# A change to a kernel

A Trainium2 kernel in raw Bass. Each change is traced through the code before it is run; then its result is given, and at the end why.

## The inputs

From the reference program:

~~~python
D_MODEL = 1024
BATCH = 1
SEQ = 512
DEPTH = 2
GRID_W = 64
CTX_LEN = 256
N_EVEN = (DEPTH + 1) // 2
N_ODD = DEPTH // 2
RMS_EPS = 1e-6
POOL_WIDTH = D_MODEL // 2
POOL_WINDOWS = (2, 4, 8, 16)
POOL_GROUP = POOL_WIDTH // len(POOL_WINDOWS)
HG_WIDTH = D_MODEL // 2
HG_HEAD_DIM = 128
HG_HEADS = HG_WIDTH // HG_HEAD_DIM
HG_CHUNK = 64
AB_IN = POOL_WIDTH + 5 * HG_WIDTH
AB_MIX = POOL_WIDTH + HG_WIDTH
ATT_HEAD_DIM = 128
ATT_HEADS = D_MODEL // ATT_HEAD_DIM
ATT_KV_HEADS = 2
ATT_GROUP = ATT_HEADS // ATT_KV_HEADS
ATT_IN = (ATT_HEADS + 2 * ATT_KV_HEADS) * ATT_HEAD_DIM
Q_BLOCK = 128
ROPE_THETA = 10000.0
FFN_HIDDEN = ((8 * D_MODEL + 3 * 256 - 1) // (3 * 256)) * 256
F32 = jnp.float32
N_A_LAYERS = DEPTH // 2
N_B_LAYERS = DEPTH - N_A_LAYERS
GATED_NORM_EPS = 1e-5
SSM_EXPAND = 2
SSM_D_INNER = SSM_EXPAND * D_MODEL
SSM_HEAD_DIM = 64
SSM_N_HEADS = SSM_D_INNER // SSM_HEAD_DIM
SSM_N_GROUPS = 8
SSM_D_STATE = 128
SSM_CONV = 4
SSM_CHUNK = 128
FFN_DIM = 2816
def setup_inputs(seed=0):
    out = dict(first_inputs(seed))
    for name, value in second_inputs(seed + 1).items():
        if name != "x":
            out[name + "_2"] = value
    return out
def setup_inputs(seed=0):
    import zlib
    import numpy as np
    out = dict(_drawn_inputs(seed))
    spreads = {}
    factors = {'norm_g': 2.796,
     'hg_lower': 8.0,
     'hg_onorm_g': 8.0,
     'att_qnorm_g': 8.0,
     'att_knorm_g': 8.0,
     'a_norm_2': 4.427,
     'ssm_conv_b_2': 4.906,
     'ssm_d_2': 200.0,
     'ssm_norm_2': 6.759,
     'kv_norm_2': 8.0,
     'b_norm_2': 8.0,
     'ffn_norm_2': 6.104}
    for name, (base, spread) in spreads.items():
        noise = np.random.default_rng([zlib.crc32(name.encode()), seed]).standard_normal(out[name].shape)
        drawn = base * np.exp(spread * noise) if base else spread * noise
        out[name] = __import__('jax').numpy.asarray(drawn.astype(out[name].dtype))
    for name, factor in factors.items():
        out[name] = (out[name] * factor).astype(out[name].dtype)
    return out
~~~

## The kernel

This version passes the check below. Parts that the changes do not touch are left out, as marked.

~~~python
import numpy as np
import concourse.bass as bass
from concourse import mybir
from contextlib import ExitStack
P = 128
D = 1024
ND = D // P
TL, TC = 512, 256
TA = TL + TC
HID = 2816
NH = HID // P
EPS = 1e-6
GEPS = 1e-5
RAW, SPL = 4, 2
KC = 11
NBANK = 4
# ... lines 17 to 21 left out
NG = 8
NSH = 32
SCALE = float(P) ** -0.5
# ... lines 25 to 27 left out
for _name, _w in (("ada_b", 96), ("norm_g", 64), ("pool_scale", 4), ("hg_lower", 16), ("onorm", 1), ("qn", 1), ("kn", 1),
                  ("a_norm", 8), ("conv_w", 128), ("conv_b", 32), ("ssm_norm", 16), ("d_skip", 16), ("kv_norm", 8),
                  ("b_norm", 8), ("ffn_norm", 16), ("ffn_conv", 264), ("final_norm", 8), ("dt_bias", 1), ("a_log", 1), ("c", 16)):
    VEC[_name] = (_n, _w)
    _n += _w
# ... lines 33 to 39 stand in the diff
NCST = _n
STOP = None
LN_EXP = "natural_log_exp_and_others"
def upto(taken, n, seed=0):
    return taken[0], taken[1] + n + seed
class Counts:
    def __init__(self, make):
        self.make, self.sems, self.at = make, {}, {}
# ... lines 48 to 53 left out
def build(nc, xT, ctxT, cvec, vecs, cst, ada0n, ada0, ada1, w_ab_in, w_ab_out, w_pool, w_f0u, w_f0d, w_att_in, w_att_out,
# ... lines 55 to 58 left out
    with ctx:
# ... lines 60 to 69 left out
        K = 1024
# ... lines 71 to 81 left out
        ones = seq("ones", [P, P])
        ident = seq("ident", [P, P])
# ... lines 84 to 86 left out
        epsv = seq("epsv", [P, 4])
# ... lines 88 to 93 left out
        ps = [two[i // 2][:, 512 * (i % 2):512 * (i % 2) + 512] for i in range(8)]
        def V(name, i=0, n=1):
            a, w = VEC[name]
            return vec[:, a + i:a + i + n]
# ... lines 98 to 100 left out
        def arena(name, shape, off, dt=f32):
            return at(name, shape, A0 + off, dt)
# ... lines 103 to 112 left out
        cnt = Counts(lambda n: ctx.enter_context(nc.semaphore(n)))
# ... lines 114 to 117 left out
        mm_free = cnt.take("mm_free", 0)[0]
        const_in = cnt.take("const_in", 0)[0]
        phase_in = cnt.take("phase_in", 0)[0]
        waited = cnt.take("waited", 0)[0]
        act_step = cnt.take("act_step", 0)[0]
        dve_step = cnt.take("dve_step", 0)[0]
        steps = {"act": 0, "dve": 0}
        def astep(ins):
            steps["act"] += 1
            ins.then_inc(act_step, 1)
            nc.scalar.wait_ge(act_step, steps["act"])
# ... lines 129 to 133 left out
        def sig(eng, ins, taken, n=1):
            sent[taken] = sent.get(taken, 0) + n
            ins.then_inc(taken[0], n)
            eng.wait_ge(*upto(taken, sent[taken]))
# ... lines 138 to 140 left out
            def __init__(self):
                phases.append(self)
            def sp(self, sp): pass
            def pool(self, pool): pass
            def act(self, act): pass
            def dve(self, dve): pass
            def pe(self, pe): pass
        def loaded(n_dmas):
            progress["phase_in"] += n_dmas
            return 16 * progress["phase_in"]
# ... lines 151 to 153 left out
        class Side:
            def sp(self, sp, i, j): pass
            def act_first(self, act): pass
            def dve_first(self, dve): pass
            def act(self, act, i, q): pass
            def dve(self, dve, i, q): pass
            def pe(self, pe, i, n): pass
        class Gemm(Phase):
# ... lines 162 to 187 left out
            def sp(self, sp):
                def turn(i, a):
# ... lines 190 to 197 left out
            def pool(self, pool):
                def turn(i, a):
# ... lines 200 to 215 left out
            def pe(self, pe):
# ... lines 217 to 220 left out
                def first_pair():
                    pe.wait_ge(split_done, RAW + self.chunk0 + SPL)
                    lat = (self.rhs, lambda n: ps[self.bank(n)][:, 0:self.t])
# ... lines 224 to 236 left out
                def turn(i, a):
# ... lines 238 to 299 left out
            def all_read(self):
# ... lines 301 to 403 left out
            def __init__(self, t=TL, acc=None, bufs=None, bank=6, name="sq", between=()):
                self.n, self.bank, self.between = t, bank, between
                self.acc, self.bufs = wk[0] if acc is None else acc, wk[2:4] if bufs is None else bufs
                self.sq_ready, self.sq_added, self.sq_summed = cnt.take(f"{name}_ready", ND), cnt.take(f"{name}_added", ND - 2), cnt.take(f"{name}_summed", 1)
                self.done = upto(self.sq_summed, 1)
# ... lines 409 to 412 left out
            def act(self, act, t, src):
                if t >= 3:
                    act.wait_ge(*upto(self.sq_added, t - 2))
                nc.scalar.activation(self.buf(t), src, ACT.Square, scale=1.0 / 32).then_inc(self.sq_ready[0], 1)
# ... lines 417 to 430 left out
            def __init__(self):
                self.sum = SquareSum()
                self.rstd_ready = cnt.take("rstd_ready", 1)
                self.done = upto(self.rstd_ready, 1)
# ... lines 435 to 438 left out
            def act(self, g, act, t):
                if t == 0:
                    nc.scalar.preload_act_table_set(LN_EXP)
                act.wait_ge(*g.tile_read(t))
                self.sum.act(act, t, x[:, t])
            def pe(self, pe, t):
                self.sum.pe(pe, t)
# ... lines 446 to 479 left out
            def pe(self, pe, t):
                if t < ND - 1:
                    self.sum.pe(pe, t)
# ... lines 483 to 501 left out
            def pe(self, pe, t):
                self.sum.pe(pe, t)
# ... lines 504 to 532 left out
            def __init__(self, gain, next_gain):
                super().__init__(gain)
                self.next_gain = next_gain
                self.hi, self.lo = cnt.take("h_hi_ready", ND), cnt.take("h_lo_ready", ND)
# ... lines 537 to 573 left out
            def __init__(self, gain):
                super().__init__(gain)
                self.csum = SquareSum(TC, csq[2], csq, 7, "csq")
                self.c_rstd = cnt.take("c_rstd", 1)
# ... lines 578 to 588 left out
            def pe(self, pe, t):
                self.sum.pe(pe, t)
                self.csum.pe(pe, t)
# ... lines 592 to 596 left out
            def __init__(self, dst, t, r=None):
                self.dst, self.t, self.sum = dst, t, SquareSum(t)
                self.r = (rstd if r is None else r)[:, 0:t]
                self.rstd_ready = cnt.take("rstd_ready", 1)
                self.done = upto(self.rstd_ready, 1)
# ... lines 602 to 609 left out
            def pe(self, pe, t):
                self.sum.pe(pe, t)
# ... lines 612 to 638 left out
            def pe(self, pe):
                for k in range(self.nt):
                    pe.wait_ge(self.sq_ready[0], self.sq_ready[1] + k + 1)
                    nc.tensor.matmul(ps[6][:, 0:self.t], ones[:], self.bufs[k % 2][:, 0:self.t], start=k == 0,
                                     stop=k == self.nt - 1).then_inc(self.sq_summed[0], 1)
        class Apply(Phase):
# ... lines 645 to 653 left out
            def dve(self, dve):
# ... lines 655 to 657 left out
                for k in range(self.nt + 1):
# ... lines 659 to 661 left out
                    if k >= 1:
# ... lines 663 to 665 left out
                        if self.shift:
                            ins = nc.vector.scalar_tensor_tensor(self.lo(q), src, self.shift(q), hi, ALU.add, ALU.subtract)
# ... lines 668 to 670 left out
            def act(self, act):
                for k in range(self.nt):
                    act.wait_ge(self.scaled[0], self.scaled[1] + k + 1)
                    bias = self.shift(k) if self.shift else 0.0
                    sig(nc.scalar, nc.scalar.activation(self.hi(k), wk[k % 2][:, 0:self.t], ACT.Identity, bias=bias), self.hi_ready)
        class Residual(Phase):
            def __init__(self, xt, yt, nt, t, gain, rms, gate=None):
                super().__init__()
                self.x, self.y, self.nt, self.t, self.gain, self.rms, self.gate = xt, yt, nt, t, gain, rms, gate
                self.scaled, self.added = cnt.take("y_scaled", nt), cnt.take("x_added", nt)
# ... lines 681 to 699 left out
            def __init__(self, name, off):
                self.raw = [arena(f"{name}_raw{i}", [P, D], off + 4 * K * i) for i in range(2)]
                self.c = arena(f"{name}_c", [P, 2, D], off + 8 * K)
                self.junk = [arena(f"{name}_junk{i}", [P, D], off + (16 + 4 * i) * K) for i in range(2)]
        class AdaC(Phase):
            def __init__(self, bufs, gate):
                super().__init__()
                self.bufs, self.gate = bufs, gate
                self.c_in, self.c_ready = cnt.take("c_in", 32), cnt.take("c_ready", 1)
            def sp(self, sp):
                if self.gate:
                    sp.wait_ge(*self.gate)
                for v in range(2):
                    sp.dma_start(self.bufs.c[:, v], cvec[v:v + 1, :].to_broadcast([P, D])).then_inc(self.c_in[0], 16)
            def act(self, act):
                act.wait_ge(*upto(self.c_in, 32))
                sig(nc.scalar, nc.scalar.activation(self.bufs.c[:, :], self.bufs.c[:, :], ACT.Silu), self.c_ready)
# ... lines 717 to 719 left out
            def __init__(self, w, layer, bufs):
                self.w, self.layer, self.bufs, self.m0, self.col = w, layer, bufs, 32 * layer, 16 - 16 * layer
# ... lines 722 to 731 left out
            def __init__(self, rows, first, per, until):
                self.rows, self.first, self.per, self.until = rows, first, per, until
            def sp(self, sp, i, a, j):
                pair = RAW * i + j - 3
                if 0 <= pair < RAW * self.until:
                    for q in range(2):
                        self.rows.load(sp, self.first + 2 * pair + q, q)
# ... lines 739 to 888 left out
            def pe(self, pe, i, n):
                if (i, n) == (7, 1):
                    pe.wait_ge(*upto(self.folded, ND))
                    nc.tensor.matmul(ps[6][:], ones[:], self.acc, start=True, stop=True).then_inc(self.sum[0], 1)
# ... lines 893 to 1027 left out
        LAT, CTX = slice(TC, TA), slice(0, TC)
# ... lines 1029 to 1050 left out
            def __init__(self):
                super().__init__()
                self.val = loaded(2)
                self.diff, self.lb = cnt.take("lb_diff", 1), cnt.take("lb_ready", 1)
# ... lines 1055 to 1063 left out
            def act(self, act):
                act.wait_ge(self.diff[0], self.diff[1] + 1)
                sig(nc.scalar, nc.scalar.activation(lbv, small[:, 24:32], ACT.Sigmoid), self.lb)
        class Windows:
            def __init__(self, edges):
                self.edges = edges
                self.ready = cnt.take("pool_y", 4)
# ... lines 1071 to 1105 left out
        class Hgrn(Phase):
# ... lines 1107 to 1136 left out
            def chunks(self, *use):
                return self.slot(*use)[:, 0:TA].rearrange("p (c t) -> p c t", c=NCH)
# ... lines 1139 to 1154 left out
            def order(self, d):
                return [1, 0, 5, 4, 3, 2] if d else list(range(NCH))
            def sp(self, sp):
                sp.wait_ge(*upto(self.windows.ready, 4))
                sp.dma_start(p_w[:, :, :], w_pool).then_inc(phase_in, 16)
# ... lines 1160 to 1258 left out
            def act(self, act):
# ... lines 1260 to 1277 left out
                for h in range(HEADS + 1):
# ... lines 1279 to 1299 left out
                    if t >= 0:
                        act.wait_ge(*self.ready("sum", t))
                        sig(nc.scalar, nc.scalar.activation(sq, self.slot("sum", t)[:, 0:TA], ACT.Ln, scale=1.0 / P, bias=epsv[:, 0:1]), self.sum_read)
                        nc.scalar.activation(sq, sq, ACT.Exp, scale=-0.5).then_inc(self.rstd[0], 1)
# ... lines 1304 to 1309 left out
            def dve(self, dve):
# ... lines 1311 to 1335 left out
                def mask(h, l):
# ... lines 1337 to 1339 left out
                    nc.vector.copy_predicated(hg_a[h % 2][:, :, :], m, self.chunks("level", h, l)).then_inc(self.masked[0], 1)
                dve.wait_ge(*self.gate)
                queries(0)
                dve.wait_ge(phase_in, self.windows.edges)
# ... lines 1344 to 1393 left out
        def y_evac(dst, cdst=None):
            def act(g, act, i, a):
                for n in range(g.per):
# ... lines 1397 to 1402 left out
                    ins.then_inc(mm_free, 1)
            return act
        class Swiglu:
            def __init__(self, t, hi_buf, lo_buf):
                self.t, self.hi_buf, self.lo_buf = t, hi_buf, lo_buf
                self.silu, self.gated, self.hi = cnt.take("silu_ready", NH), cnt.take("swiglu_gated", NH), cnt.take("hid_hi_ready", NH)
# ... lines 1409 to 1421 left out
            def dve(self, g, dve, i, a):
                for q in range(2):
                    val = g.out(2 * q + 1)
                    dve.wait_ge(chunk_done, g.tile(i, 2 * q + 1))
                    dve.wait_ge(self.silu[0], self.silu[1] + 2 * i + q + 1)
                    nc.vector.tensor_tensor(val, wk[q][:, 0:self.t], val, ALU.mult).then_inc(self.gated[0], 1)
                    dve.wait_ge(self.hi[0], self.hi[1] + 2 * i + q + 1)
# ... lines 1429 to 1502 stand in the diff
                self.gate, self.val = gate, loaded(2)
            def sp(self, sp):
                sp.wait_ge(*self.gate)
                for name, dst in (("cos2", r2_cos), ("sin2", r2_sin)):
                    a, w = CST[name]
                    sp.dma_start(dst[:], cst[0:32, a:a + w]).then_inc(phase_in, 16)
        class RopeEvac:
# ... lines 1510 to 1513 left out
                self.swapped, self.turned, self.roped = cnt.take("rope_swapped", tiles), cnt.take("rope_parts", 2 * tiles), cnt.take("roped", tiles)
            def act(self, g, act, i, a):
                for n in range(4):
                    g.side.act(act, i, n)
                    if 4 * a + n < self.tiles:
                        act.wait_ge(self.roped[0], self.roped[1] + 4 * i + n + 1)
# ... lines 1520 to 1524 left out
                    nc.scalar.copy(dst, src).then_inc(mm_free, 1)
            def dve(self, g, dve, i, a):
                if a == 0:
                    dve.wait_ge(phase_in, self.val)
                    dve.wait_ge(*self.tail.done)
                for n in range(4):
# ... lines 1531 to 1534 left out
                    if 4 * a + n < self.tiles:
                        v, w, t = g.out(n)[0:32], ps[6 + n % 2][0:32, :], wk[2 + n % 2][0:32, :]
                        dve.wait_ge(self.scaled[0], self.scaled[1] + m + 1)
                        nc.vector.stream_shuffle(w, v, SWAP).then_inc(self.swapped[0], 1)
                        dve.wait_ge(self.swapped[0], self.swapped[1] + m + 1)
# ... lines 1540 to 1542 left out
                        nc.vector.tensor_tensor(v, v, t, ALU.add).then_inc(self.roped[0], 1)
        class NextGain(Side):
            def __init__(self, gain):
                self.gain, self.free = gain, cnt.take("h_free", ND - 1)
                self.scaled, self.hi, self.lo = cnt.take("x_scaled", ND), cnt.take("h_hi_ready", ND), cnt.take("h_lo_ready", ND)
# ... lines 1548 to 1560 left out
            def dve(self, dve, i, n):
                if (i, n) != (2, 3):
                    return
                for k in range(ND):
# ... lines 1565 to 1577 stand in the diff
                        pe.wait_ge(*upto(self.copied, i - 1))
                    for j, (src, _) in enumerate(g):
                        last = nc.tensor.transpose(ps[6 + i % 2][:, j * P:(j + 1) * P], src, ident[:])
                    last.then_inc(self.turned[0], 1)
            def act(self, act):
                for i, g in enumerate(self.groups):
                    act.wait_ge(*upto(self.turned, i + 1))
                    for j, (_, dst) in enumerate(g):
                        ins = nc.scalar.copy(dst, ps[6 + i % 2][:, j * P:(j + 1) * P])
                    sig(nc.scalar, ins, self.copied)
# ... lines 1588 to 1596 stand in the diff
                self.pt, self.pt_copied = cnt.take("pt_in_ps", 2 * n), cnt.take("pt_copied", 2 * n)
                self.pv, self.hi, self.lo = cnt.take("pv_in_ps", h), cnt.take("att_hi", h), cnt.take("att_lo", h)
                self.done = upto(self.lo, h)
# ... lines 1600 to 1602 left out
            def pe(self, pe):
# ... lines 1604 to 1610 left out
                def turned(u):
                    pe.wait_ge(*upto(self.p_normed, u + 1))
                    for g in range(2):
                        if u >= 1:
                            pe.wait_ge(*upto(self.pt_copied, 2 * u + g - 1))
                        for c in range(4 * g, 4 if g == 0 else 6):
                            last = nc.tensor.transpose(ps[4 + g][:, c % 4 * P:(c % 4 + 1) * P], s_buf[u % 4][:, c * P:(c + 1) * P], ident[:])
# ... lines 1618 to 1623 stand in the diff
                    for c in ((0, 1), (2,), (3, 4), (5,))[quarter]:
# ... lines 1625 to 1636 stand in the diff
                for u in range(self.n + 7):
                    if 0 <= u - 1 < self.n:
                        m = u - 1
# ... lines 1640 to 1647 left out
                    if u >= 10 and (u - 10) % 4 == 0:
                        h = (u - 10) // 4
                        dve.wait_ge(*upto(self.hi, h + 1))
                        nc.vector.tensor_tensor(self.heads[h]["lo"], ps[6 + h % 2][:], self.heads[h]["hi"].bitcast(f32), ALU.subtract).then_inc(self.lo[0], 1)
            def act(self, act):
                for u in range(self.n + 6):
# ... lines 1654 to 1669 left out
                    if u >= 9 and (u - 9) % 4 == 0:
                        h = (u - 9) // 4
                        act.wait_ge(*upto(self.pv, h + 1))
                        nc.scalar.copy(self.heads[h]["hi"], ps[6 + h % 2][:]).then_inc(self.hi[0], 1)
# ... lines 1674 to 1687 left out
        class Dilated(Phase):
# ... lines 1689 to 1705 left out
            def sp(self, sp):
                sp.wait_ge(*self.early)
                for name, dst in (("band", d_band), ("dilated", d_mask)):
                    a, w = CST[name]
                    sp.dma_start(dst[:], cst[:, a:a + w]).then_inc(phase_in, 16)
# ... lines 1711 to 1809 left out
            def act(self, act):
# ... lines 1811 to 1815 left out
                for u in range(16 + 5):
# ... lines 1817 to 1830 left out
                    if u < 16:
# ... lines 1832 to 1835 left out
                        for n in range(4):
                            ins = nc.scalar.activation(d_p[u % 4][:, 256 * n:256 * n + 256], two[u % 2][:, 256 * n:256 * n + 256], ACT.Exp,
                                                       bias=self.col(u, "neg")[:, n:n + 1], scale=SCALE, accum_out=self.col(u, "sum")[:, n:n + 1])
# ... lines 1839 to 1852 left out
        class SsmConv:
            def __init__(self, tail):
                self.tail, self.scaled = tail, cnt.take("scaled", 48)
                self.first, self.tap, self.out = cnt.take("conv_first", 32), cnt.take("conv_tap", 2 * 32), cnt.take("conv_out", 32)
# ... lines 1857 to 1869 left out
            def dve(self, g, dve, i, a):
                if a == 0:
                    dve.wait_ge(*self.tail.done)
                for n in range(4):
# ... lines 1874 to 1881 left out
                    for e, j in enumerate((2, 1, 0)):
# ... lines 1883 to 1885 left out
                        ins = nc.vector.scalar_tensor_tensor(acc[:, back:TL], g.out(n)[:, 0:TL - back], w, acc[:, back:TL], ALU.mult, ALU.add)
# ... lines 1887 to 1911 left out
        class DtSide(Side):
# ... lines 1913 to 1942 left out
            def act(self, act, i, n):
# ... lines 1944 to 1946 left out
                bias = vec[0:NSH, a:a + 1]
# ... lines 1948 to 1974 left out
            def dve(self, dve, i, n):
# ... lines 1976 to 1978 left out
                bias = vec[0:NSH, a:a + 1]
# ... lines 1980 to 2021 left out
        class Ssd(Phase):
# ... lines 2023 to 2043 left out
            def pe(self, pe):
# ... lines 2045 to 2052 left out
                def head(g):
                    _, b, cc = tiles(g)
# ... lines 2055 to 2107 left out
                for g in range(NG):
                    _, b, cc = tiles(g)
# ... lines 2110 to 2192 left out
            def dve(self, dve):
# ... lines 2194 to 2215 left out
                def tokens(g):
# ... lines 2217 to 2229 left out
                for g in range(NG):
# ... lines 2231 to 2249 left out
                    for k in range(4):
                        for t in range(2):
                            x_, e = zx[:, 16 + 2 * g + t], s_e[t][:]
                            if k:
                                dve.wait_ge(*upto(self.y_step, 8 * g + 2 * (k - 1) + t + 1))
                            if k == 0:
                                dve.wait_ge(*upto(self.e_ready, 2 * g + t + 1))
                                dve.wait_ge(*upto(self.yo, 2 * g + t + 1))
                                ins = nc.vector.tensor_tensor(e, e, ps[6 + t][:], ALU.mult)
                            elif k == 1:
                                dve.wait_ge(*upto(self.yd, 4 * g + 2 * t + 2))
                                ins = nc.vector.tensor_tensor(e, e, ps[4 + t][:], ALU.add)
                            elif k == 2:
                                ins = nc.vector.scalar_tensor_tensor(e, x_, vec[:, a + 2 * g + t:a + 2 * g + t + 1], e, ALU.mult, ALU.add)
                            else:
                                ins = nc.vector.tensor_tensor(x_, e, zx[:, 2 * g + t], ALU.mult)
# ... lines 2266 to 2268 left out
        class ConvFfn:
            def __init__(self, layer, tail):
                self.layer, self.tail, self.scaled = layer, tail, cnt.take("scaled", 2 * NH)
                self.first, self.tap = cnt.take("conv_first", 2 * NH), cnt.take("conv_tap", 4 * NH)
                self.silu, self.gated, self.hi = cnt.take("silu_ready", NH), cnt.take("swiglu_gated", NH), cnt.take("hid_hi_ready", NH)
# ... lines 2274 to 2289 left out
            def dve(self, g, dve, i, a):
                if a == 0:
                    dve.wait_ge(*self.tail.done)
                for q in range(2):
                    m = 2 * i + q
                    for e in range(2):
# ... lines 2296 to 2299 left out
                        for j in (1, 0):
# ... lines 2301 to 2303 left out
                            nc.vector.scalar_tensor_tensor(wk[n][:, back:TL], g.out(n)[:, 0:TL - back], self.col(i, n, j), wk[n][:, back:TL],
                                                           ALU.mult, ALU.add).then_inc(self.tap[0], 1)
# ... lines 2306 to 2310 left out
                    nc.vector.tensor_tensor(self.hid(hid_lo, i, q), gate, self.hid(hid_hi, i, q).bitcast(f32), ALU.subtract).then_inc(mm_free, 2)
        class Load(Phase):
            def __init__(self):
                super().__init__()
            def sp(self, sp):
                sp.dma_start(vec[:], vecs).then_inc(const_in, 16)
                a, w = CST["ident"]
                sp.dma_start(ident[:], cst[:, a:a + w]).then_inc(const_in, 16)
            def dve(self, dve):
# ... lines 2320 to 2322 left out
                for sem_, n in SEEDS:
                    if n and sem_ is not mm_free and sem_ is not chunk_done and sem_ is not split_done:
                        dve.sem_inc(sem_, n)
                dve.wait_ge(const_in, 32)
            def act(self, act):
                act.sem_inc(mm_free, NBANK)
                act.wait_ge(const_in, 32)
                act.wait_ge(dve_step, 1)
            def pool(self, pool):
                pool.sem_inc(split_done, RAW)
            def pe(self, pe):
                pe.sem_inc(chunk_done, SPL)
                pe.wait_ge(dve_step, 1)
                pe.wait_ge(const_in, 32)
        class Store(Phase):
            def __init__(self, rms):
                super().__init__()
                self.rms, self.scaled = rms, cnt.take("out_scaled", ND)
# ... lines 2341 to 2357 left out
        gain = lambda v, q, l=0: lambda k: gains[l][:, v, q, k:k + 1]
# ... lines 2359 to 2371 left out
        gm = Gemm(w_ab_in, 24, 1, 8, hrhs, ctx_rhs=crhs, evac_act=z_evac_act, peel=(1, 2, 3, 4, 5), gate_k=ap.tile_ready, gate_c=apc.tile_ready, rows=turns0,
# ... lines 2373 to 2376 left out
        gm = OutGemm(w_ab_out, 1, 8, lambda k: (mix_hi[k][:, LAT], mix_lo[k][:, LAT]), tail, ctx_rhs=lambda k: (mix_hi[k][:, CTX], mix_lo[k][:, CTX]),
                     k_gate=lambda k: upto(hg.pool_lo, 4) if k < 4 else upto(hg.mix_lo, k - 3), banks=(0, 1, 2), ctx_banks=(3, 4, 5))
        def product(tail, g):
# ... lines 2380 to 2391 left out
        gm = OutGemm(w_f0d, 2, KC, lambda k: (hid_hi[:, k], hid_lo[:, k]), tail, gate=rows1.done,
# ... lines 2393 to 2395 left out
        lat = LatChainSide(gain(0, 3), tail, gain(0, 0, 1), shift(0, 0, 1))
# ... lines 2397 to 2399 left out
        gm = OutGemm(w_f0d, 2, KC, lambda k: (hidc_hi[:, k], hidc_lo[:, k]), tail, gate=guc.all_read, t=TC, hi_act=True)
        z1 = arena("z1", [P, 12, TA], 48 * K)
        v1 = arena("v1", [P, 12, P], 84 * K)
        o1_hi = [arena(f"o1_hi{h}", [P, TL], (48 + 3 * h) * K, f32r) for h in range(8)]
        o1_lo = [arena(f"o1_lo{h}", [P, TL], (90 + 2 * h) * K, f32r) for h in range(8)]
        def z1_evac(g, act, i, a):
            for n in range(4):
                act.wait_ge(chunk_done, g.tile(i, n))
                dst = z1[:, bass.ds(4 * i + n, 1)].rearrange("p o t -> p (o t)")
                ins = nc.scalar.copy(dst[:, 0:TL], g.out(n))
                if a == 2:
                    ins = nc.scalar.copy(dst[:, TL:TA], g.ctx_out(n))
# ... lines 2412 to 2425 stand in the diff
        r = NormAddGainTail(gain(0, 3, 1), vgain("a_norm"))
        gm = ffn_add(w_f1u, w_f1d, ap, Swiglu(TL, hid_hi, hid_lo), r)
        sc = SsmConv(r)
        dt = DtSide(at_.done)
        gm = Gemm(w_ssm, 48, 1, 8, hrhs, evac_act=sc.act, evac_dve=sc.dve, peel=(1, 2, 3, 4), gate_k=r.tile_ready, table=ACT.Silu, side=dt, early=r)
        s = Ssd(gm, sc.out, dt)
        r = AddGainTail(vgain("ffn_norm"))
        gm = product(r, OutGemm(w_ssm_out, 2, 8, lambda k: (ssm_hi[k][:], ssm_lo[k][:]), r, gate=s.y_tile(NG - 1, 1), bank_gate=upto(s.rs, NG),
# ... lines 2434 to 2441 left out
        gm = Gemm(w_kv, 12, 1, 8, hrhs, evac_act=re.act, evac_dve=re.dve, peel=(1, 2), early=r, side=ng, free_k=ng.free[0])
        ng.last_read = (chunk_done, gm.tile(2, 3))
        re = RopeEvac(q2, 24, tuple(range(8, 24)), rt.val, 24, r)
        gm = Gemm(w_q, 24, 1, 8, hrhs, evac_act=re.act, evac_dve=re.dve, peel=(1, 2, 3, 4, 5), early=ng)
        tk = Tokens([(kv[:, 6 + v, c * P:(c + 1) * P], v2[:, v * 4 + c]) for v in range(6) for c in range(4)], gm.all_read)
        at_ = Dilated(tk.done, ng.last_read)
        r = AddGainTail(vgain("ffn_norm", 8))
        gm = product(r, OutGemm(w_o, 1, 8, lambda k: (o2_hi[k][:], o2_lo[k][:]), r, k_gate=lambda k: upto(at_.lo, k + 1), banks=(4, 5, 7, 3)))
# ... lines 2450 to 2454 left out
        def _(sp):
# ... lines 2456 to 2458 left out
        def _(pool):
# ... lines 2460 to 2462 left out
        def _(act):
# ... lines 2464 to 2466 left out
        def _(dve):
            for ph in phases[:STOP]:
                ph.dve(dve)
        @block.tensor
# ... lines 2471 to 2476 stand in the diff
        a, w = CST[name]
        c[:v.shape[0], a:a + w] = v.reshape(v.shape[0], w)
    put("ident", np.eye(P))
    t = np.arange(TL)
# ... lines 2481 to 2499 stand in the diff
    band = np.concatenate([np.where(k_ >= q_, 0, NEG), np.where(k_ <= q_, 0, NEG)], 1)
    put("band", np.stack([np.where(np.arange(2 * P) < P, NEG, band)] + [band] * 3, 1))
    put("dilated", np.concatenate([np.where(k_ <= q_, 0, NEG), np.where(((q_ - k_) % 4 == 0) & (k_ <= q_), 0, NEG)], 1))
    put("ssd_mask", np.where(s_ <= t_, 0, NEG))
    pe = np.zeros((4, 4, 8))
    for g in range(4):
        w = 2 << g
        for a, n in ((0, TC), (1, TL)):
            tt = np.arange(n)
# ... lines 2509 to 2512 left out
def kernel(**inp):
    import concourse.bacc as bacc
    from concourse.bass_utils import run_bass_kernel_spmd as run
    inp = {k: np.asarray(v) for k, v in inp.items()}
    def chunks(w, kt, order=None):
# ... lines 2518 to 2522 left out
    def cols(v):
        return np.ascontiguousarray(v.reshape(-1, P).T)
    def pairs(n):
        return np.arange(2 * n).reshape(2, n).T.reshape(-1)
    vecs = np.zeros((P, NVEC), np.float32)
    def put(name, v):
        a, w = VEC[name]
        vecs[:v.shape[0], a:a + w] = v
    put("ada_b", cols(inp["ada_b"]))
    put("norm_g", cols(inp["norm_g"]))
# ... lines 2533 to 2540 stand in the diff
    put("ssm_norm", cols(inp["ssm_norm_2"]))
    put("d_skip", cols(np.repeat(inp["ssm_d_2"].reshape(-1), 64)))
    put("kv_norm", cols(inp["kv_norm_2"]))
    put("b_norm", cols(inp["b_norm_2"]))
# ... lines 2545 to 2547 left out
    put("final_norm", cols(inp["final_norm_2"]))
    put("dt_bias", inp["ssm_dt_bias_2"].reshape(NSH, 1))
    put("a_log", inp["ssm_a_log_2"].reshape(NSH, 1))
# ... lines 2551 to 2556 stand in the diff
        "ada0n": np.ascontiguousarray(inp["ada_w"][0][:, :2 * D].reshape(ND, P, 2 * D)),
        "ada0": np.ascontiguousarray(inp["ada_w"][0][:, 2 * D:].T.reshape(32, P, D)), "ada1": np.ascontiguousarray(inp["ada_w"][1].T.reshape(48, P, D)),
# ... lines 2559 to 2565 stand in the diff
        "w_o": chunks(inp["att_w_o_2"][0], 8),
        "w_f2u": chunks(inp["ffn_w_up_2"][0], 8, pairs(NH)), "w_f2d": chunks(inp["ffn_w_down_2"][0], KC),
        "w_f3u": chunks(inp["ffn_w_up_2"][1], 8, pairs(NH)), "w_f3d": chunks(inp["ffn_w_down_2"][1], KC),
    }
# ... lines 2570 to 2575 left out
~~~

## The check

Each version is built for the chip and then run in the instruction-level simulator with its race detector on. The run must end, and the outputs must be finite and agree with the reference within bounds. A version can fail by a data race, a semaphore race, a deadlock, NaN or inf, wrong values, a read of memory that it has not written, or a refusal by the build. The simulator fills memory that was never written with NaN and refuses most reads of bytes that still belong to an earlier tile.

## Change 1, to the kernel above

~~~diff
--- before.py
+++ after.py
@@ -33,7 +33,7 @@
 NVEC = _n
 CST = {}
 _n = 0
-for _name, _w in (("ident", 128), ("rot1", 128), ("cos1", TL), ("sin1", TL), ("cos2", TL), ("sin2", TL),
+for _name, _w in (("ident", 128), ("cos1", TL), ("sin1", TL), ("cos2", TL), ("sin2", TL),
                   ("hg_mask", 5 * 128), ("band", 1024), ("dilated", 256), ("pool_edge", 4 * 32), ("ssd_mask", 128)):
     CST[_name] = (_n, _w)
     _n += _w
@@ -1429,74 +1429,80 @@
                     nc.vector.tensor_tensor(self.hid(self.lo_buf, i, q), val, self.hid(self.hi_buf, i, q).bitcast(f32),
                                             ALU.subtract).then_inc(mm_free, 2)
                     g.side.dve(dve, i, q)
-        r_cos = arena("r_cos", [P, TL], 121 * K)
-        r_sin = arena("r_sin", [P, TL], 123 * K)
-        r_rot = arena("r_rot", [P, P], 125 * K)
-        r_sq = [arena(f"r_sq{i}", [P, TA], (32 + 3 * i) * K) for i in range(2)]
-        r_rs = [arena(f"r_rs{i}", [P, TA], (38 + 3 * i) * K) for i in range(2)]
-        r_t = [arena(f"r_t{i}", [P, TL], (44 + 2 * i) * K) for i in range(2)]
+        r_cos = arena("r_cos", [P, TL], 114 * K)
+        r_sin = arena("r_sin", [P, TL], 116 * K)
+        r_swap = [arena("r_swap0", [P, TL], 96 * K), arena("r_swap1", [P, TL], 118 * K)]
+        r_sq = [arena(f"r_sq{i}", [P, TA], (84 + 3 * i) * K) for i in range(2)]
+        r_rs = [arena(f"r_rs{i}", [P, TA if i >= 8 else TL], (90 + 2 * i if i < 3 else 10 + 2 * i if i < 9 else 29) * K) for i in range(10)]
+        SWAP = [(i + 16) % 32 for i in range(32)]
+        class HeadSide(Side):
+            def __init__(self, heads, chain, tables_free):
+                self.heads, self.chain, self.val, self.tables_free = heads, chain, loaded(2), tables_free
+                n = len(heads)
+                self.head_sq, self.head_sum, self.head_rstd = cnt.take("head_sq", n), cnt.take("head_sum", n), cnt.take("head_rstd", n)
+                self.product = None
+                self.last_q = max(m for m, (_, t, _) in enumerate(heads) if t == TL)
+            def sums(self, m):
+                return (ps[7][:], None) if self.heads[m][1] == TL else (ps[4 + m % 2][:], ps[4 * (m % 2)][:, 0:TC])
+            def sp(self, sp, i, j):
+                if isinstance(i, int) and (i, j) == (1, 0):
+                    sp.wait_ge(*self.tables_free)
+                    for name, dst in (("cos1", r_cos), ("sin1", r_sin)):
+                        a, w = CST[name]
+                        sp.dma_start(dst[:], cst[:, a:a + w]).then_inc(phase_in, 16)
+            def dve_first(self, dve):
+                self.chain.dve_first(dve)
+            def act(self, act, i, n):
+                self.chain.act(act, i, n)
+                t = 4 * i + n
+                if t < len(self.heads):
+                    x_, w, _ = self.heads[t]
+                    act.wait_ge(mm_free, NBANK + self.product.tile0 + t + 1)
+                    if t >= 2:
+                        act.wait_ge(*upto(self.head_sum, t - 1))
+                    nc.scalar.activation(r_sq[t % 2][:, 0:w], x_, ACT.Square).then_inc(self.head_sq[0], 1)
+                m = t - 1
+                if 0 <= m < len(self.heads):
+                    w, r = self.heads[m][1], r_rs[m]
+                    lat, ctx_ = self.sums(m)
+                    act.wait_ge(*upto(self.head_sum, m + 1))
+                    if ctx_ is not None:
+                        astep(nc.scalar.activation(r[:, TL:w], ctx_, ACT.Ln, scale=1.0 / P, bias=epsv[:, 0:1]))
+                    astep(nc.scalar.activation(r[:, 0:TL], lat, ACT.Ln, scale=1.0 / P, bias=epsv[:, 0:1]))
+                    nc.scalar.activation(r[:, 0:w], r[:, 0:w], ACT.Exp, scale=-0.5).then_inc(self.head_rstd[0], 1)
+            def pe(self, pe, i, n):
+                self.chain.pe(pe, i, n)
+                m = 4 * i + n - 1
+                if 0 <= m < len(self.heads):
+                    w = self.heads[m][1]
+                    lat, ctx_ = self.sums(m)
+                    pe.wait_ge(*upto(self.head_sq, m + 1))
+                    if m >= 1:
+                        pe.wait_ge(*upto(self.head_rstd, m))
+                    if ctx_ is not None:
+                        nc.tensor.matmul(ctx_, ones[:], r_sq[m % 2][:, TL:w], start=True, stop=True)
+                    nc.tensor.matmul(lat, ones[:], r_sq[m % 2][:, 0:TL], start=True, stop=True).then_inc(self.head_sum[0], 1)
+                if m == self.last_q + 2:
+                    pe.wait_ge(*upto(self.head_rstd, self.last_q + 1))
         class Rope(Phase):
-            def __init__(self, tiles, which, gate, temps):
+            def __init__(self, side):
                 super().__init__()
-                self.tiles, self.which, self.gate, self.val, self.temps = tiles, which, gate, loaded(3), temps
-                n = len(tiles)
-                self.head_sq, self.head_sum, self.head_rstd = cnt.take("head_sq", n), cnt.take("head_sum", n), cnt.take("head_rstd", n)
-                self.head_normed, self.rotated, self.rope_cos = cnt.take("head_normed", n), cnt.take("rotated", n), cnt.take("rope_cos", n)
-                self.rope_sin, self.roped = cnt.take("rope_sin", n), cnt.take("roped", n)
+                self.side, n = side, len(side.heads)
+                self.head_normed, self.swapped = cnt.take("head_normed", n), cnt.take("rope_swapped", n)
+                self.rope_cos, self.rope_sin, self.roped = cnt.take("rope_cos", n), cnt.take("rope_sin", n), cnt.take("roped", n)
                 self.done = upto(self.roped, n)
-            def sp(self, sp):
-                sp.wait_ge(*self.gate)
-                for name, dst in (("cos", r_cos), ("sin", r_sin), ("rot", r_rot)):
-                    a, w = CST[f"{name}{self.which}"]
-                    sp.dma_start(dst[:], cst[:, a:a + w]).then_inc(phase_in, 16)
-            def act(self, act):
-                act.wait_ge(*self.gate)
-                for j, (x_, t, gain) in enumerate(self.tiles):
-                    if gain is not None:
-                        sig(nc.scalar, nc.scalar.activation(r_sq[j % 2][:, 0:t], x_, ACT.Square), self.head_sq)
-                        act.wait_ge(*upto(self.head_sum, j + 1))
-                        if j >= 2:
-                            act.wait_ge(*upto(self.head_normed, j - 1))
-                        r = r_rs[j % 2]
-                        if t > TL:
-                            astep(nc.scalar.activation(r[:, TL:t], ps[2 * (j % 2) + 1][:, 0:t - TL], ACT.Ln, scale=1.0 / P, bias=epsv[:, 0:1]))
-                        astep(nc.scalar.activation(r[:, 0:TL], ps[2 * (j % 2)][:, 0:TL], ACT.Ln, scale=1.0 / P, bias=epsv[:, 0:1]))
-                        sig(nc.scalar, nc.scalar.activation(r[:, 0:t], r[:, 0:t], ACT.Exp, scale=-0.5), self.head_rstd)
-            def pe(self, pe):
-                pe.wait_ge(*self.gate)
-                pe.wait_ge(phase_in, self.val)
-                for j in range(len(self.tiles) + 1):
-                    if j < len(self.tiles) and self.tiles[j][2] is not None:
-                        t = self.tiles[j][1]
-                        pe.wait_ge(*upto(self.head_sq, j + 1))
-                        if t > TL:
-                            nc.tensor.matmul(ps[2 * (j % 2) + 1][:, 0:t - TL], ones[:], r_sq[j % 2][:, TL:t], start=True, stop=True)
-                        nc.tensor.matmul(ps[2 * (j % 2)][:, 0:TL], ones[:], r_sq[j % 2][:, 0:TL], start=True, stop=True).then_inc(self.head_sum[0], 1)
-                    if j >= 1:
-                        m = j - 1
-                        if self.tiles[m][2] is not None:
-                            pe.wait_ge(*upto(self.head_normed, m + 1))
-                        if m >= 2:
-                            pe.wait_ge(*upto(self.rope_sin, m - 1))
-                        nc.tensor.matmul(ps[4 + m % 2][:, 0:TL], r_rot[:], self.tiles[m][0][:, 0:TL], start=True, stop=True).then_inc(self.rotated[0], 1)
             def dve(self, dve):
-                dve.wait_ge(*self.gate)
-                dve.wait_ge(phase_in, self.val)
-                for j in range(len(self.tiles) + 1):
-                    if j < len(self.tiles) and self.tiles[j][2] is not None:
-                        x_, t, gain = self.tiles[j]
-                        dve.wait_ge(*upto(self.head_rstd, j + 1))
-                        sig(nc.vector, nc.vector.scalar_tensor_tensor(x_, x_, gain, r_rs[j % 2][:, 0:t], ALU.mult, ALU.mult), self.head_normed)
-                    if j >= 1:
-                        m = j - 1
-                        x_, tt = self.tiles[m][0], self.temps[m % 2]
-                        dve.wait_ge(*upto(self.rotated, m + 1))
-                        sig(nc.vector, nc.vector.tensor_tensor(tt[:], r_sin[:], ps[4 + m % 2][:, 0:TL], ALU.mult), self.rope_sin)
-                        sig(nc.vector, nc.vector.tensor_tensor(x_[:, 0:TL], x_[:, 0:TL], r_cos[:], ALU.mult), self.rope_cos)
-                        sig(nc.vector, nc.vector.tensor_tensor(x_[:, 0:TL], x_[:, 0:TL], tt[:], ALU.add), self.roped)
+                dve.wait_ge(phase_in, self.side.val)
+                for j, (x_, t, gain) in enumerate(self.side.heads):
+                    w, q = r_swap[j % 2][:], x_[:, 0:TL]
+                    dve.wait_ge(*upto(self.side.head_rstd, j + 1))
+                    sig(nc.vector, nc.vector.scalar_tensor_tensor(x_, x_, gain, r_rs[j][:, 0:t], ALU.mult, ALU.mult), self.head_normed)
+                    sig(nc.vector, nc.vector.stream_shuffle(w, q, SWAP), self.swapped)
+                    sig(nc.vector, nc.vector.tensor_tensor(w, w, r_sin[:], ALU.mult), self.rope_sin)
+                    sig(nc.vector, nc.vector.tensor_tensor(q, q, r_cos[:], ALU.mult), self.rope_cos)
+                    sig(nc.vector, nc.vector.tensor_tensor(q, q, w, ALU.add), self.roped)
         r2_cos = arena("r2_cos", [32, TL], 128 * K)
         r2_sin = arena("r2_sin", [32, TL], 130 * K)
-        SWAP = [(i + 16) % 32 for i in range(32)]
         class RopeTables(Phase):
             def __init__(self, gate):
                 super().__init__()
@@ -1565,13 +1571,17 @@
                     dve.wait_ge(*upto(self.hi, k + 1))
                     nc.vector.tensor_tensor(h_lo[:, k], ps[4 + k % 2][:], h_hi[:, k].bitcast(f32), ALU.subtract).then_inc(self.lo[0], 1)
         class Tokens(Phase):
-            def __init__(self, pairs, gate):
+            def __init__(self, pairs, gate, inside=False):
                 super().__init__()
+                self.inside = inside
                 self.groups = [pairs[i:i + 4] for i in range(0, len(pairs), 4)]
                 self.gate = gate
                 self.turned, self.copied = cnt.take("turned", len(self.groups)), cnt.take("turned_copied", len(self.groups))
                 self.done = upto(self.copied, len(self.groups))
             def pe(self, pe):
+                if not self.inside:
+                    self.turn(pe)
+            def turn(self, pe):
                 pe.wait_ge(*self.gate)
                 for i, g in enumerate(self.groups):
                     if i >= 2:
@@ -1588,9 +1598,10 @@
         s_buf = [arena(f"s_buf{i}", [P, 6 * P], 3 * K * i) for i in range(4)]
         pt_buf = [arena(f"pt_buf{i}", [P, 6, TL], (20 + 12 * i) * K) for i in range(2)]
         class Attention(Phase):
-            def __init__(self, heads, gate):
+            def __init__(self, heads, rope, tokens):
                 super().__init__()
-                self.heads, self.gate, self.n = heads, gate, 4 * len(heads)
+                self.rope, self.tokens = rope, tokens
+                self.heads, self.n = heads, 4 * len(heads)
                 n, h = self.n, len(heads)
                 self.qk, self.row_max, self.neg_max = cnt.take("qk_in_ps", n), cnt.take("row_max", n), cnt.take("neg_max", n)
                 self.p_exp, self.p_inv, self.p_normed = cnt.take("p_exp", n), cnt.take("p_inv", n), cnt.take("p_normed", n)
@@ -1618,6 +1629,8 @@
                         last.then_inc(self.pt[0], 1)
                 def values(h, quarter):
                     if quarter == 0:
+                        if h == 0:
+                            pe.wait_ge(*self.tokens.done)
                         if h >= 2:
                             pe.wait_ge(*upto(self.lo, h - 1))
                         pe.wait_ge(*upto(self.pt_copied, 8 * h + 8))
@@ -1625,12 +1638,16 @@
                         last = nc.tensor.matmul(ps[6 + h % 2][:], self.heads[h]["values"][c], pt_buf[h % 2][:, c], start=c == 0, stop=c == 5)
                     if quarter == 3:
                         last.then_inc(self.pv[0], 1)
-                pe.wait_ge(*self.gate)
+                nq = len(self.heads)
                 for u in range(self.n + 6):
+                    if u % 16 == 0 and u < self.n:
+                        pe.wait_ge(*upto(self.rope.roped, nq + u // 16 + 1))
                     if 0 <= u - 2 < self.n:
                         turned(u - 2)
                     if u < self.n:
                         scores(u)
+                    if u == 0:
+                        self.tokens.turn(pe)
                     if u >= 6:
                         values((u - 6) // 4, (u - 6) % 4)
             def dve(self, dve):
@@ -2412,14 +2429,16 @@
                 ins.then_inc(mm_free, 1)
                 g.side.act(act, i, n)
         cc = CtxChainSide(gain(1, 3), tail, gain(1, 0, 1), shift(1, 0, 1))
+        hs = HeadSide([(z1[:, j, 0:TL], TL, V("qn")) for j in range(8)] + [(z1[:, 8 + j], TA, V("kn")) for j in range(2)], cc, lat.done)
         gm = Gemm(w_att_in, 12, 1, 8, lambda k: (h_hi[:, k], h_lat_lo[:, k]), ctx_rhs=crhs, ctx_from=8, evac_act=z1_evac, peel=(1, 2), gate=lat.done,
-                  side=cc, gate_ctx=cc.done)
-        rp = Rope([(z1[:, j, 0:TL], TL, V("qn")) for j in range(8)] + [(z1[:, 8 + j], TA, V("kn")) for j in range(2)], 1, gm.all_read, r_t)
-        tk = Tokens([(z1[:, 10 + v, c * P:(c + 1) * P], v1[:, v * 6 + c]) for v in range(2) for c in range(6)], rp.done)
+                  side=hs, gate_ctx=cc.done)
+        hs.product = gm
+        rp = Rope(hs)
+        tk = Tokens([(z1[:, 10 + v, c * P:(c + 1) * P], v1[:, v * 6 + c]) for v in range(2) for c in range(6)], gm.all_read, inside=True)
         at_ = at1 = Attention([dict(q=[z1[:, h, n * P:(n + 1) * P] for n in range(4)],
                               keys=[(z1[:, 8 + h // 4, 0:TL], 0, TL), (z1[:, 8 + h // 4, TL:TA], TL, TC)],
                               values=[v1[:, (h // 4) * 6 + c] for c in range(6)],
-                              hi=o1_hi[h][:], lo=o1_lo[h][:]) for h in range(8)], tk.done)
+                              hi=o1_hi[h][:], lo=o1_lo[h][:]) for h in range(8)], rp, tk)
         r = NormAddTail(gain(0, 1, 1))
         gm = OutGemm(w_att_out, 1, 8, lambda k: (o1_hi[k][:], o1_lo[k][:]), r, k_gate=lambda k: upto(at1.lo, k + 1))
         ap = Apply(xt, ND, TL, gain(0, 2, 1), shift(0, 1, 1), hhi, hlo, r)
@@ -2471,6 +2490,9 @@
         def _(pe):
             for ph in phases[:STOP]:
                 ph.pe(pe)
+def head_dims():
+    r = np.arange(32)
+    return np.concatenate([64 * (q // 2) + 16 * (q % 2) + r % 16 + 32 * (r // 16) for q in range(4)])
 def tables():
     c = np.zeros((P, NCST), np.float32)
     def put(name, v):
@@ -2481,19 +2503,14 @@
     inv = 10000.0 ** (-np.arange(32, dtype=np.float32) / np.float32(32))
     pos = [(t // 64).astype(np.float32), (t % 64).astype(np.float32)]
     ang = [p[None, :] * inv.astype(np.float32)[:, None] for p in pos]
-    put("cos1", np.concatenate([np.cos(ang[0])] * 2 + [np.cos(ang[1])] * 2))
-    put("sin1", np.concatenate([np.sin(ang[0])] * 2 + [np.sin(ang[1])] * 2))
+    sign = np.concatenate([-np.ones((32, 1)), np.ones((32, 1))] * 2)
+    order = head_dims()
+    put("cos1", np.concatenate([np.cos(ang[0])] * 2 + [np.cos(ang[1])] * 2)[order])
+    put("sin1", (sign * np.concatenate([np.sin(ang[0])] * 2 + [np.sin(ang[1])] * 2))[order])
     inv2 = np.power(np.float32(500000.0), -np.arange(0, 32, 2, dtype=np.float32) / np.float32(32))
     a2 = t.astype(np.float32)[None, :] * inv2[:, None]
     put("cos2", np.concatenate([np.cos(a2), np.cos(a2), np.ones((96, TL))]))
     put("sin2", np.concatenate([-np.sin(a2), np.sin(a2), np.zeros((96, TL))]))
-    for name, halves in (("rot1", [(0, 32), (64, 32)]),):
-        r = np.zeros((P, P))
-        for a, h in halves:
-            for i in range(h):
-                r[a + h + i, a + i] = -1.0
-                r[a + i, a + h + i] = 1.0
-        put(name, r)
     s_, t_ = np.arange(P)[:, None], np.arange(P)[None, :]
     put("hg_mask", np.stack([(s_ // (2 * half) == t_ // (2 * half)) & (s_ // half != t_ // half) for half in LEVELS[:5]], 1).astype(np.float32))
     q_, k_ = np.arange(P)[:, None], np.arange(P)[None, :]
@@ -2533,8 +2550,8 @@
     put("pool_scale", cols(inp["pool_scale"]))
     put("hg_lower", cols(inp["hg_lower"]))
     put("onorm", cols(inp["hg_onorm_g"]))
-    put("qn", cols(inp["att_qnorm_g"]))
-    put("kn", cols(inp["att_knorm_g"]))
+    put("qn", cols(inp["att_qnorm_g"])[head_dims()])
+    put("kn", cols(inp["att_knorm_g"])[head_dims()])
     put("a_norm", cols(inp["a_norm_2"]))
     put("conv_w", cols(inp["ssm_conv_w_2"]))
     put("conv_b", cols(inp["ssm_conv_b_2"]))
@@ -2551,6 +2568,8 @@
     put("c", np.stack([inp["c"].reshape(ND, P).T, inp["c_ctx"].reshape(ND, P).T], 2).reshape(P, 2 * ND))
     head_order = [0, 1, 2, 3, 20, 21, 22, 23] + [4 + 4 * part + h for h in range(4) for part in range(4)]
     ssm = inp["ssm_w_in_2"][0]
+    heads = np.arange(10)[:, None] * P + head_dims()[None, :]
+    att_in = inp["att_w_in"][0][:, np.concatenate([heads.reshape(-1), np.arange(10 * P, 12 * P)])]
     arrays = {
         "xT": np.ascontiguousarray(inp["x"][0].T), "ctxT": np.ascontiguousarray(inp["ctx"][0].T),
         "cvec": np.stack([inp["c"].reshape(-1), inp["c_ctx"].reshape(-1)]), "vecs": vecs, "cst": tables(),
@@ -2559,7 +2578,7 @@
         "w_ab_in": chunks(inp["ab_w_in"][0], 8, head_order), "w_ab_out": chunks(inp["ab_w_out"][0], 8),
         "w_pool": np.ascontiguousarray(inp["pool_w"][0].transpose(1, 0, 2)),
         "w_f0u": chunks(inp["ffn_w_in"][0], 8, pairs(NH)), "w_f0d": chunks(inp["ffn_w_out"][0], KC),
-        "w_att_in": chunks(inp["att_w_in"][0], 8), "w_att_out": chunks(inp["att_w_out"][0], 8),
+        "w_att_in": chunks(att_in, 8), "w_att_out": chunks(inp["att_w_out"][0], 8),
         "w_f1u": chunks(inp["ffn_w_in"][1], 8, pairs(NH)), "w_f1d": chunks(inp["ffn_w_out"][1], KC),
         "w_ssm": chunks(ssm[:, :6144], 8), "w_dt": np.ascontiguousarray(ssm[:, 6144:].reshape(ND, P, NSH).transpose(1, 0, 2)),
         "w_ssm_out": chunks(inp["ssm_w_out_2"][0], 8), "w_kv": chunks(inp["w_kv_2"], 8), "w_q": chunks(inp["att_w_q_2"][0], 8),
~~~

### Trace

1. Hunks in order:
   - CST loses `rot1`.
   - `r_cos`/`r_sin` move to 114K/116K. `r_swap` sits at 96K and 118K, `r_sq` at 84K and 87K, and ten `r_rs` buffers are spread out. `SWAP` moves earlier.
   - `HeadSide` is new: Square, ones-matmul and Ln/Exp inside the w_att_in gemm, on ps[7], ps[4], ps[5], ps[0] and semaphores head_sq, head_sum, head_rstd.
   - `Rope` becomes DVE only.
   - `Tokens` gets `inside`/`turn`.
   - `Attention` replaces `gate` with `rope` and `tokens`.
   - The wiring, the host tables, gains and `att_in` columns follow `head_dims()`.

2. Buffer sizes: a TL tile is 2K and a TA tile is 3K. `r_rs` 0..2 lie at 90, 92, 94K. 3..7 lie at 16..26K. 8 is at 26..29K and 9 at 29..32K. `r_sq` covers 84..90K. Nothing here overlaps internally, and z1 (12 tiles of 3K from 48K) ends at 84K. `r[:, TL:w]` occurs only for m=8 and 9, which are the TA-sized tiles. The contents of 16..32K, 96..98K and 114..120K during the gemm are in left-out lines, so nothing is concluded there. The table DMA does carry `sp.wait_ge(*self.tables_free)`, set to `lat.done`.

3. Square for tile t: z1_evac copies, increments mm_free, then calls the side. `act.wait_ge(mm_free, NBANK + self.product.tile0 + t + 1)` covers the seed of 4 plus this tile. Does t=8 have an unsignalled latent copy? The ctx copy after it carries the increment on the same engine. The Trainium skill calls the ScalarE queue strict FIFO. The old `gm.all_read` readers depended on the same increment, so this adds a nearer reader rather than a new relation. `tile0` is defined in left-out lines.

4. `r_sq` reuse: t=2 waits `upto(head_sum, 1)`, the matmul of m=0, before rewriting buffer 0. t=9 waits 8, covering m=7. Correct.

5. PE at 4i+n-1=m: (0,1) gives m=0 and waits head_sq 1. (1,3) gives m=6 and waits head_sq 7, head_rstd 6. (2,2) gives m=9 and waits 10 and 9. ACT slot t does Square t, then Ln/Exp of m=t-1 after head_sum m+1. PE slot t needs only ACT slot t-1, and ACT slot t needs PE slot t. No cycle arises whether the side call stands before or after the tile's matmuls. Could `chain.act` wait on a chain matmul two slots ahead? The chain body is left out; inside one slot the chain is called first on both engines.

6. Single bank ps[7] for q sums: m waits head_rstd m, so the Ln of m-1 has read it. Key banks: m=8 uses ctx ps[0] and lat ps[4]; m=9 uses ctx ps[4] and lat ps[5]. Does m=9 clobber ps[4] while m=8 is read? head_rstd 9 is waited first. Is ps[0] still tile 8's output? With bank(n) presumably n, head_sq 9 follows the copy of tile 8, and no fourth group exists. The ctx bank mapping is left out; the choice 4+m%2 fits one ctx bank per tile. `m == self.last_q + 2` waits 8, already implied by 9.

7. ACT steps: the ctx Ln and lat Ln are each `astep`, so each waits for itself before the in-place Exp. Exp increments head_rstd, and DVE and PE are the ones that wait. PSUM inputs with SBUF output are legal, as are fp32 ones-matmuls.

8. DVE Rope: `wait_ge(phase_in, self.side.val)`. The side takes `loaded(2)` and issues exactly two DMAs at (1,0). head_rstd j+1 implies Square j has read x_, so the in-place norm is ordered. Each of the five operations waits on its own `sig`, so `w` and `q` are never read stale. The removed PE wait (`rope_sin`) protected ps[4] and ps[5], which Rope no longer uses.

9. Rotation arithmetic: position 32q+r holds dimension 64(q//2)+16(q%2)+r%16+32(r//16). A swap by 16 within each quadrant exchanges d and d+32. The old matrix gave output d = -x[d+32] and output d+32 = +x[d]. `sign` is -1 for the first 32 of each 64 and +1 for the next, permuted by the same `order`. The cosine, the gains and the weight columns of ten heads are permuted alike, and value columns 1280..1535 stay. q·k is unchanged by a common permutation. `SWAP` is its own inverse, so mask direction is immaterial.

10. Attention start: nq=8, so u=0 waits roped 9, meaning all eight q and key 0. u=16 waits 10, meaning key 1, first used by head 4 at u=16. Correct.

11. Scores at u=0 precede `gm.all_read`. Does it hit an unread gemm bank? roped 9 follows head_rstd 9, produced in ACT slot t=9 after the copies of tiles 8 and 9, so ps[0] and ps[1] are free, with the ctx sum in ps[0] also read. Tiles 10 and 11, in ps[2] and ps[3], may be pending; scores(0) should use the first pair, though its line is left out. `turn` then waits `all_read` before ps[6], ps[7] and scores(1). ACT's read of the m=9 sums in ps[4]/ps[5] precedes the copy of tile 11, so `all_read` covers `turned(0)` too.

12. Tokens: three groups. Group 2 waits copied 1. ACT is in Tokens.act by then and needs only `turned`, so PE and ACT alternate without a cycle. `values(0,0)` waits `tokens.done`. v1 at 84..90K overlays `r_sq`; ACT has already waited head_sum 10, so those reads are finished.

13. DVE may still be roping key 1 from `r_rs[9]` (29..32K) while scores(0) runs. pt_buf0 (20..32K) is written only after p_normed. Printed lines do not show which engine takes the maximum. If DVE does, its queue and the `sig` waits put it after Rope. o1_lo at 90..106K is written by DVE after Rope, and o1_hi[7] at 69..71K misses key 1 at 75..78K.

14. Removed `Attention.gate`: only `pe.wait_ge(*self.gate)` appears in the printed code; the act and dve loops open directly. HeadSide forwards `act`, `pe` and `dve_first`, not `act_first` or `sp`. Whether the chain has those is left out.

15. Weighing: no printed line leads to a failure. The riskiest new access is scores(0) ahead of `all_read`, closed by `pe.wait_ge(*upto(self.rope.roped, nq + u // 16 + 1))` for the first two banks. The remaining doubt is the unseen arena map and chain schedule. The forecast is a pass.

Verdict before the run: it passes the check (chance of passing: 73 in 100).

### Result

The version passed the check. It also gave the right result on a Trainium2 chip.

## Why change 1 passed

A near version failed with a data race:

~~~text
PsumBankConflict: PSUM bank conflict (core 0): PE WRITE(two0) and the earlier Activation READ(two0) both use PSUM bank 1, partitions 0-31, and nothing orders them: the earlier instruction is Activation instruction #465 and engine PE is only synchronized with Activation instructions through #462.
Prior Instruction I-4102 : ACT Activation wait:S[head_sum]>=10 out=[dt.float32@r_rs9_185_set+512:[[768, 128], [1, 256]]] in=[dt.float32@two0_set+512:[[1024, 128], [1, 256]], dt.float32@epsv_66_set:[[4, 128], [1, 1]], 0.0078125, 0] func=ActivationFunctionType.Ln  update:S[act_step]++1
[cut]
~~~

From that version to this one:

~~~diff
--- before.py
+++ after.py
@@ -1444,5 +1444,5 @@
                 self.last_q = max(m for m, (_, t, _) in enumerate(heads) if t == TL)
             def sums(self, m):
-                return (ps[7][:], None) if self.heads[m][1] == TL else (ps[4 + m % 2][:], ps[m % 2][:, 0:TC])
+                return (ps[7][:], None) if self.heads[m][1] == TL else (ps[4 + m % 2][:], ps[4 * (m % 2)][:, 0:TC])
             def sp(self, sp, i, j):
                 if isinstance(i, int) and (i, j) == (1, 0):
@@ -1478,5 +1478,5 @@
                     lat, ctx_ = self.sums(m)
                     pe.wait_ge(*upto(self.head_sq, m + 1))
-                    if 1 <= m <= self.last_q:
+                    if m >= 1:
                         pe.wait_ge(*upto(self.head_rstd, m))
                     if ctx_ is not None:
~~~

The tightest place is attention starting before the projection is fully read. At u=0, `pe.wait_ge(*upto(self.rope.roped, nq + u // 16 + 1))` waits for roped 9. That proves only head_rstd 9, the Exp of m=8, and nothing about the Ln reads of m=9.

The near version put the context sum of m=9 in `ps[m % 2]`, which is ps[1]. The reader in its message waits `S[head_sum]>=10`, writes `r_rs9` at +512 and reads two0 at +512: exactly that Ln. PE was ordered with ACT only through #462, the reader being #465. The conflicting write is likely scores(0) into two0; the message cuts its id.

Here `ps[4 * (m % 2)]` gives ps[0] to m=8, which head_rstd 9 covers, and ps[4] to m=9. Because ps[4] also holds the latent sum of m=8, `if m >= 1` now makes PE wait head_rstd 9 before overwriting it. Later use of ps[4] and ps[5] in `turned(0)` comes after `turn`, gated by `gm.all_read`. ACT copies tile 11 after the m=9 reads; the body of `all_read` is left out. The rule comes from the message and the Trainium skill's PSUM page: two engines on one bank and quadrant must be ordered, whatever the address.

The trace in hindsight. Step 11 decided the case, with step 6: head_rstd 9 covers tiles 8 and 9 and the m=8 sum in ps[0], and the m=9 sums in ps[4] and ps[5] are covered by `all_read`. Recounted, head_rstd 9 is what roped 9 gives, and PE at m=9 waits head_sq 10 and head_rstd 9. Step 6 rested on "bank(n) presumably n", step 11 on the unseen scores line and `all_read` body, step 3 on `tile0`, steps 2, 5 and 14 on the unseen arena map and chain. The simulator pass settles those doubts for the simulator, and the correct chip result supports it for that run. The trace did not say that moving the m=9 context sum out of two0 is what makes the early scores safe.

To carry over. When a phase starts early on a count that proves all but the last item of a side computation, list the PSUM banks the last item still reads and check that none belongs to the first early write. If that item's bank is moved, check the wait before its new bank is overwritten.
